# A change to a kernel

A Trainium2 kernel in raw Bass. Each change is traced through the code before it is run; then its result is given, and at the end why.

## The inputs

From the reference program:

~~~python
D_MODEL = 1024
BATCH = 1
SEQ = 512
DEPTH = 2
GRID_W = 64
GLA_HEADS = 4
GLA_DK = 64
GLA_DV = 128
GLA_RANK = 16
GLA_TAU = 16.0
GLA_CHUNK = 64
NA_HEADS = 8
NA_DH = 64
WIN_H = 8
WIN_W = 16
Q_BLOCK_W = 16
K_BLOCK_W = 32
N_EXPERTS = 32
N_GROUPS = 4
EXPERTS_PER_GROUP = N_EXPERTS // N_GROUPS
TOP_K = 2
D_EXPERT = 512
MOE_BLOCK = 128
GLA_QK_W = GLA_HEADS * GLA_DK
GLA_V_W = GLA_HEADS * GLA_DV
NA_W = NA_HEADS * NA_DH
MIX_W = GLA_V_W + NA_W
IN_W = 2 * GLA_QK_W + 2 * GLA_V_W + 2 * GLA_RANK + 3 * NA_W
EPS = 1e-6
NEG = -1e30
kernel_name = "hybrid_gla_natten_grouped_moe_encoder"
_drawn_inputs = setup_inputs
def setup_inputs(seed: int = 0) -> dict:
    key = jax.random.key(seed)
    ks = jax.random.split(key, 20)
    nrm = lambda k, s: jax.random.normal(k, s, jnp.float32)
    D = D_MODEL
    return {
        "x": nrm(ks[0], (BATCH, SEQ, D)),
        "c": nrm(ks[1], (BATCH, D)),
        "w_ada": nrm(ks[2], (DEPTH, D, 6 * D)) * (0.5 * D ** -0.5),
        "b_ada": nrm(ks[3], (DEPTH, 6 * D)) * 0.02,
        "attn_norm": 1.0 + 0.05 * nrm(ks[4], (DEPTH, D)),
        "ffn_norm": 1.0 + 0.05 * nrm(ks[5], (DEPTH, D)),
        "w_in": nrm(ks[6], (DEPTH, D, IN_W)) * D ** -0.5,
        "gla_gate_w": nrm(ks[7], (DEPTH, 2, GLA_RANK, GLA_QK_W)) * GLA_RANK ** -0.5,
        "gla_gate_b": 0.1 * nrm(ks[8], (DEPTH, 2, GLA_QK_W)),
        "gla_out_norm": 1.0 + 0.05 * nrm(ks[9], (DEPTH, GLA_DV)),
        "na_q_norm": 1.0 + 0.05 * nrm(ks[10], (DEPTH, NA_DH)),
        "na_k_norm": 1.0 + 0.05 * nrm(ks[11], (DEPTH, NA_DH)),
        "na_rpb": 0.02 * nrm(ks[12], (DEPTH, NA_HEADS, 2 * WIN_H - 1, 2 * WIN_W - 1)),
        "w_out": nrm(ks[13], (DEPTH, MIX_W, D)) * MIX_W ** -0.5,
        "router_w": nrm(ks[14], (D, N_EXPERTS)) * D ** -0.5,
        "router_b": 0.01 * nrm(ks[15], (N_EXPERTS,)),
        "w1": nrm(ks[16], (DEPTH, N_EXPERTS, D, D_EXPERT)) * D ** -0.5,
        "w3": nrm(ks[17], (DEPTH, N_EXPERTS, D, D_EXPERT)) * D ** -0.5,
        "w2": nrm(ks[18], (DEPTH, N_EXPERTS, D_EXPERT, D)) * D_EXPERT ** -0.5,
    }
def setup_inputs(seed=0):
    import zlib
    import numpy as np
    out = dict(_drawn_inputs(seed))
    spreads = {}
    factors = {'na_q_norm': 8.0, 'na_k_norm': 4.388, 'na_rpb': 8.0}
    for name, (base, spread) in spreads.items():
        noise = np.random.default_rng([zlib.crc32(name.encode()), seed]).standard_normal(out[name].shape)
        drawn = base * np.exp(spread * noise) if base else spread * noise
        out[name] = __import__('jax').numpy.asarray(drawn.astype(out[name].dtype))
    for name, factor in factors.items():
        out[name] = (out[name] * factor).astype(out[name].dtype)
    return out
~~~

## The kernel

This version passes the check below. Parts that the changes do not touch are left out, as marked.

~~~python
from contextlib import ExitStack
import concourse.bass as bass
from concourse import mybir
F32 = mybir.dt.float32
I32 = mybir.dt.int32
ALU = mybir.AluOpType
ACT = mybir.ActivationFunctionType
AX = mybir.AxisListType.X
P = 128
T = 512
D = 1024
L = 2
KD = D // P
TT = T // P
ROWS, COLS = 8, 64
# ... lines 16 to 23 left out
NEG = -1e30
TAU_INV = 1.0 / 16.0
# ... lines 26 to 28 left out
RPB_PAD = 16
KEY_AT = [0, 1, 3, 4]
RPB_OFF = [0, -8, -8, -16]
MASK_OF = [0, 1, 1, 2]
# ... lines 33 to 45 left out
    def at(self, l, n):
        assert self.first + n > 0
        return l * self.per + self.first + n
def tile_plan():
    t = [(("x", 1, tt, h), "ad"[h]) for tt in range(TT) for h in range(2)]
    t += [(("q", d), "a") for d in range(2)] + [(("ada", 0), "d"), (("ada", 0, 1), "d")]
    t += [(("k", d), "a") for d in range(2)] + [(("ada", 1), "d"), (("lf",), "a")]
    t += [(("v", 0, c), "a") for c in range(3)] + [(("ada", 2), "d"), (("v", 0, 3), "a")]
# ... lines 54 to 59 left out
    t += [(("ada", 3), "d"), (("ada", 3, 1), "d")] + [(("g", h), "a") for h in range(2)]
    t += [(("U", s), "d") for s in range(TT - 1)]
    t += [(("P", 7, c), "a") for c in range(TT)] + [(("g", h), "a") for h in range(2, 4)]
    fill = [[("kn", 0)], [("kn", 1)], [("kn", 2)], [("kn", 3)], [("vf", 0)],
            [("vf", 1), ("vt", 0, 0), ("vt", 0, 1)],
            [("ada", 4), ("vf", 2), ("vt", 1, 0), ("vt", 1, 1), ("vf", 3), ("vt", 2, 0), ("vt", 2, 1), ("vt", 3, 0),
             ("vt", 3, 1)]]
    who = {"kn": "d", "ada": "d", "kms": "a", "vf": "a", "vt": "a"}
    for n, lev in enumerate(LEVELS):
        for c in range(TT):
            t += [(("P", lev, c), "d")]
            t += [(("kms", n - 1), "a")] if c == 1 and 1 <= n <= 4 else []
        t += [(k, who[k[0]]) for k in fill[n]]
    for pre in ("qn", "o"):
# ... lines 74 to 85 stand in the diff
        elif kind == "x":
            t += [(("x", 2, at[0], h), "ad"[h]) for h in range(2)]
        else:
            t += [((kind, *at), "d")]
    t += [(("rank",), "d"), (("over",), "d"), (("slot",), "d"), (("slot2",), "d"), (("experts",), "d")]
    return t
def build(nc, A):
    plan = tile_plan()
    index = {key: n for n, (key, _) in enumerate(plan)}
    taken, seen = {}, {"a": 0, "d": 0}
    side = {("kn", i): 6 + i % 2 for i in range(4)}
# ... lines 97 to 99 left out
    mean_of = {"kn": "kms", "qn": "qms", "o": "oms"}
    def taken_at(key):
        if key[0] in mean_of:
            return index[(mean_of[key[0]], key[1])] + 0.5
        if key[0] == "S" and key[1] % 2 and key[2] == 0:
            return index[("S", key[1] - 1, 1)] + 0.5
        return index[key]
    order = sorted(plan, key=lambda e: taken_at(e[0]))
    for key, who in order:
        seen[who] += 1
        taken[key] = (who, seen[who])
    with ExitStack() as ctx:
        def sb(name, shape, dt=F32):
            return ctx.enter_context(nc.sbuf_tensor(name, shape, dt))
# ... lines 114 to 124 left out
        ident = sb("ident", [P, P])
# ... lines 126 to 129 left out
        after = sb("after", [P, P])
        before = sb("before", [P, P])
# ... lines 132 to 144 left out
        mx = sb("mx", [P, 2, 4])
        nmx = sb("nmx", [P, 2, 4])
        sm = sb("sm", [P, 2, 4])
        rsm = sb("rsm", [P, 2, 4])
# ... lines 149 to 183 left out
        qn = flat[:, 8192:8192 + 2048].rearrange("p (d t) -> p d t", d=4)
# ... lines 185 to 195 left out
        bm = [bm_early[:, h, :, :] for h in range(4)] + [bm_late[:, u, :, :] for u in range(2)]
        v_tm = z(2048).rearrange("p (c n) -> p c n", c=TT)
        sg = z(2048).rearrange("p (h n) -> p h n", h=4)
        assert Z == 6 * 4096
        cat = hT
# ... lines 201 to 205 left out
        P_sb = pool_a[:, 0:4096].rearrange("p (u c n) -> p u c n", u=4, c=4)
        PT_sb = pool_a[:, 4096:6144].rearrange("p (u c n) -> p u c n", u=2, c=4)
# ... lines 208 to 214 left out
        kn = pool_b[:, 0:2048].rearrange("p (d t) -> p d t", d=4)
        vn = pool_b[:, 2048:5632].rearrange("p (n f) -> p n f", n=7)
# ... lines 217 to 247 left out
        bank = [ctx.enter_context(nc.psum_tensor(f"bank{i}", [P, 512], F32)) for i in range(8)]
# ... lines 249 to 251 left out
        tile_ready = sig("tile_ready", len(plan))
        act_took = sig("act_took", seen["a"])
        dve_took = sig("dve_took", seen["d"])
# ... lines 255 to 285 left out
        cat_g = sig("cat_g", 1)
        bm_done = sig("bm_done", 8)
        smax_done, sexp_done = sig("smax_done", 8), sig("sexp_done", 8)
        prob_done = sig("prob_done", 8)
        on_done = sig("on_done", 4)
        cat_n = sig("cat_n", 4)
# ... lines 292 to 321 left out
        def pass_on(eng):
            eng.sem_inc(passed[id(eng)].s, 1)
# ... lines 324 to 328 left out
        def free_bank(pe, l, key):
            held = held_before(key)
            if held is not None:
                who, count = taken[held]
                took = act_took if who == "a" else dve_took
                pe.wait_ge(took.s, took.at(l, count))
            return bank_of(key)
# ... lines 336 to 340 left out
        def ap_of(v, off, dims):
            return bass.AP(tensor=v.tensor, offset=v.offset + off, ap=[v.ap[0]] + dims)
# ... lines 343 to 359 left out
        def _(sp):
# ... lines 361 to 376 left out
            for l in range(L):
# ... lines 378 to 382 left out
                def ada(m):
# ... lines 384 to 409 left out
                sp.wait_ge(tile_ready.s, tile_ready.at(l, index[("qn", 3)] + 1))
# ... lines 411 to 480 left out
        def _(pe):
            def mm(out, lhsT, rhs, start, stop):
                return nc.tensor.matmul(out, lhsT, rhs, start=start, stop=stop, skip_group_check=True)
# ... lines 484 to 501 left out
            for l in range(L):
                def norm_transposes(which, tt):
# ... lines 504 to 507 left out
                    for h in range(2):
                        out = free_bank(pe, l, ("x", which, tt, h))
                        for k in range(4):
                            rows = xn[0][tt] if which == 1 else x_sb[:, tt, :]
                            src = rows.rearrange("p (n k) -> p k n", k=KD)[:, 4 * h + k, :]
                            last = nc.tensor.transpose(out[:, k * P:(k + 1) * P], src, ident[:, :])
                        last.then_inc(tile_ready.s, 1)
                def hT_ready(which, tt):
                    pe.wait_ge(act_took.s, act_took.at(l, taken[("x", which, tt, 0)][1]))
                    pe.wait_ge(dve_took.s, dve_took.at(l, taken[("x", which, tt, 1)][1]))
# ... lines 518 to 520 left out
                def feature_tile(key, w, col):
# ... lines 522 to 524 left out
                    last.then_inc(tile_ready.s, 1)
                def token_tile(key, w, tokens):
# ... lines 527 to 529 left out
                    last.then_inc(tile_ready.s, 1)
                def ada_tile(n):
                    out = free_bank(pe, l, ("ada", n))
                    pe.wait_ge(ada_used.s, ada_used.at(l, 4 * (n + 1)))
                    if n in (0, 3):
                        mm(out[:, :], ones[:, :], acc[:, 0:512], True, True).then_inc(tile_ready.s, 1)
                        out = free_bank(pe, l, ("ada", n, 1))
                        mm(out[:, :], ones[:, :], acc[:, 512:1024], True, True).then_inc(tile_ready.s, 1)
                    else:
                        sum_chunk(out).then_inc(tile_ready.s, 1)
# ... lines 540 to 556 left out
                last.then_inc(tile_ready.s, 1)
# ... lines 558 to 563 left out
                pe.wait_ge(act_took.s, act_took.at(l, taken[("lf",)][1]))
                pe.wait_ge(gatew_in.s, gatew_in.at(l, 112))
                for c in range(TT):
                    out = free_bank(pe, l, ("z", c))
                    mm(out[:, :], lfx[:, c * P:(c + 1) * P], gatew[:, :], True, True).then_inc(tile_ready.s, 1)
# ... lines 569 to 572 left out
                for r in range(2):
                    for d in range(2):
# ... lines 575 to 578 left out
                        last.then_inc(tile_ready.s, 1)
                for c in range(2, 4):
                    token_tile(("v", 1, c), w, lambda k: hT[:, k, c * P:(c + 1) * P])
                for c in range(TT):
                    out = free_bank(pe, l, ("kx", c))
                    mm(out[:, 0:256], after[:, :], la[:, c, 0:256], True, True)
                    mm(out[:, 256:512], before[:, :], la[:, c, 256:512], True, True).then_inc(tile_ready.s, 1)
# ... lines 586 to 589 left out
                    last.then_inc(tile_ready.s, 1)
# ... lines 591 to 594 left out
                for s in range(TT - 1):
# ... lines 596 to 601 left out
                    last.then_inc(tile_ready.s, 1)
                def mean_tile(key, n, weights):
                    out = free_bank(pe, l, key)
                    pe.wait_ge(sq_done.s, sq_done.at(l, n + 1))
                    mm(out[:, :], weights[:, :], sq[:, n % 2, :], True, True).then_inc(tile_ready.s, 1)
                def level_tiles(lev, kv, qv, mean_of=None):
                    for m in range(2):
                        outs = [free_bank(pe, l, ("P", lev, 2 * m + half)) for half in range(2)]
                        for n in range(4):
                            at = (n % 2) * T + (2 * m + n // 2) * P
                            for half in range(2):
                                rows = slice(64 * half, 64 * half + 64)
                                last = mm(outs[half][:, n * P:(n + 1) * P], kv[rows, at:at + P], qv[rows, at:at + P],
                                          True, True)
                                if n == 3:
                                    last.then_inc(tile_ready.s, 1)
# ... lines 618 to 623 left out
                for n, lev in enumerate(LEVELS):
# ... lines 625 to 628 left out
                    while done < len(plan) and plan[done][0][0] in FILLERS:
                        key = plan[done][0]
                        if key[0] == "kn":
                            feature_tile(key, piece(6 + key[1] // 2), (key[1] % 2) * P)
                        elif key[0] == "ada":
# ... lines 634 to 636 left out
                        else:
                            out = free_bank(pe, l, key)
                            pe.wait_ge(act_took.s, act_took.at(l, taken[("vf", key[1])][1]))
                            for n7 in range(4 * key[2], min(4 * key[2] + 4, 7)):
                                last = nc.tensor.transpose(out[:, (n7 % 4) * P:(n7 % 4 + 1) * P],
                                                           ekx[:, key[1] % 2, n7 * 64:n7 * 64 + P], ident[:, :])
                            last.then_inc(tile_ready.s, 1)
                        done += 1
                for i, ms in ((0, None), (1, 0), (2, 1), (3, 2), (None, 3)):
                    if i is not None:
                        feature_tile(("qn", i), piece(10 + i // 2), (i % 2) * P)
# ... lines 648 to 653 stand in the diff
                    if i is not None:
                        out = free_bank(pe, l, ("o", i))
                        for c in range(TT):
                            o = out[:, c * P:(c + 1) * P]
                            mm(o, v_tm[:, c, i * P:(i + 1) * P], amat[:, c, i, :], True, False)
                            last = mm(o, st[:, c, i * P:(i + 1) * P], qd[:, i, c * P:(c + 1) * P], False, True)
# ... lines 660 to 702 stand in the diff
                def ranks(half):
                    out = bank_of(("rank",))
                    pe.wait_ge(mask_done.s, mask_done.at(l, half + 1))
                    at = 64 * half
                    mm(out[:, at:at + 64], before[:, :], mask[:, at:at + 64], half == 0, half == 1)
                    mm(out[:, at + 32:at + 64], ones[:, :], mask[:, at:at + 32], False, True)
                    if half == 0:
                        mm(out[:, 64:128], ones[:, :], R["first"][:, 0:64], False, False)
                    for tt in (2 * half, 2 * half + 1):
                        last = mm(out[0:NE, 160:161], mask[:, tt * NE:(tt + 1) * NE], ones[:, 0:1], False, tt == TT - 1)
                    return last
                for kind, *at in TAIL:
                    if kind == "y":
                        for m in range(at[1], at[2]):
                            pe.wait_ge(wo_in[m].s, wo_in[m].at(l, 16))
                            token_tile(("y", m, at[0]), wo_w[m], lambda k: cat[:, k, at[0] * P:(at[0] + 1) * P])
                    elif kind == "cv":
                        out = free_bank(pe, l, ("cv",))
                        pe.wait_ge(cv_in.s, cv_in.at(l, 1))
                        mm(out[:, 0:NE], ones[:, :], rwB_sum, True, True).then_inc(tile_ready.s, 1)
# ... lines 723 to 726 left out
                    else:
# ... lines 728 to 732 left out
                        last.then_inc(tile_ready.s, 1)
                ranks(1).then_inc(tile_ready.s, 1)
# ... lines 735 to 738 left out
                mm(out[:, NE:NE + 1], nov, ones[0:NE, 0:1], True, True).then_inc(tile_ready.s, 1)
# ... lines 740 to 743 left out
                last.then_inc(tile_ready.s, 1)
# ... lines 745 to 747 left out
                last.then_inc(tile_ready.s, 1)
# ... lines 749 to 752 left out
                mm(out[:, 0:NBLK], expert_of[0:64, :], ident[0:64, 0:NBLK], True, True).then_inc(tile_ready.s, 1)
                def turn(u, t, rnd):
# ... lines 755 to 757 left out
                    for k in range(KD):
                        src = xg[:, u, :].rearrange("p (n k) -> p k n", k=KD)[:, k, :]
# ... lines 760 to 773 left out
                def turn_g(t):
                    pe.wait_ge(blk["g_done"].s, turns(t))
                    pe.wait_ge(blk["gTs_done"].s, turns(t, 1))
                    for q in range(2):
                        src = sil[:, 256:512].rearrange("p (n q) -> p q n", q=2)[:, q, :]
# ... lines 779 to 813 left out
        def _(act):
# ... lines 815 to 819 left out
            F = nc.scalar.activation
# ... lines 821 to 824 left out
            F(ctmp[:, :], c_sb[:, :], ACT.Exp, scale=-1.0).then_inc(c_act.s, 1)
# ... lines 826 to 840 left out
            for l in range(L):
# ... lines 842 to 850 left out
                def tile(key):
                    return ready(act, l, key)
                def shift(tt):
                    b = tile(("x", 1, tt, 0))
                    for k in range(4):
                        last = F(hT[:, k, tt * P:(tt + 1) * P], b[:, k * P:(k + 1) * P], ACT.Identity,
                                 bias=B1[:, k:k + 1], scale=A1[:, k:k + 1])
                    last.then_inc(act_took.s, 1)
                def squares_of(which, tt):
                    src, at = (x_new if which == 1 else x_mid), 4 * (which - 1) + tt
                    act.wait_ge(src.s, l * TT + tt + 1)
                    link(l, F(flat[:, 8192:9216] if which == 1 else pool_a[:, 0:1024], x_sb[:, tt, :], ACT.Square,
                              accum_out=ssq[:, at:at + 1]))
# ... lines 864 to 871 left out
                def take_x(tt):
                    b = tile(("x", 2, tt, 0))
                    F(hT[:, 0:4, tt * P:(tt + 1) * P], b[:, :].rearrange("p (k n) -> p k n", k=4), ACT.Copy
                      ).then_inc(act_took.s, 1)
                def score_exp(half):
                    act.wait_ge(dve_took.s, dve_took.at(l, taken[("lg", 2 * half + 1)][1]))
                    at = slice(64 * half, 64 * half + 64)
                    F(R["score"][:, at], R["score"][:, at], ACT.Exp, scale=-1.0).then_inc(route_exp.s, 1)
                for tt in range(TT):
                    squares_of(1, tt), root_of(1, tt)
                if l == 0:
                    for l0 in range(L):
# ... lines 884 to 886 left out
                        for half in range(2):
                            rows = slice(64 * half, 64 * half + 64)
                            act.dma_start(par_all[rows, l0, 17:18], vec(A["na_q_norm"][l0], 1)).then_inc(par_in.s, 16)
                            act.dma_start(par_all[rows, l0, 18:19], vec(A["na_k_norm"][l0], 1)).then_inc(par_in.s, 16)
# ... lines 891 to 895 left out
                for d in range(2):
                    b = tile(("q", d))
                    for half in range(2):
                        for r in range(2):
                            F(q_all[64 * r:64 * r + 64, 2 * d + half, :], b[64 * half:64 * half + 64, :], ACT.Copy,
                              scale=0.125)
                    F(qT[:, d * T:(d + 1) * T], b[:, :], ACT.Copy, scale=0.125).then_inc(act_took.s, 1)
                for d in range(2):
                    b = tile(("k", d))
                    F(kT[:, d * T:(d + 1) * T], b[:, :], ACT.Copy).then_inc(act_took.s, 1)
                b = tile(("lf",))
                act.wait_ge(dve_took.s, dve_took.at(l, taken[("ada", 0)][1]))
                F(lfx[0:96, :], b[0:96, :], ACT.Copy).then_inc(act_took.s, 1)
                def take_v(m, c0, c1):
                    for c in range(c0, c1):
                        b = tile(("v", m, c))
                        F(v_tm[:, c, m * 256:(m + 1) * 256], b[:, 0:256], ACT.Copy).then_inc(act_took.s, 1)
                def take_gate(h):
                    b = tile(("g", h))
                    F(sg[:, h, :], b[:, :], ACT.Copy).then_inc(act_took.s, 1)
                take_v(0, 0, TT)
                for c in range(TT):
# ... lines 918 to 923 left out
                    F(t1, t1, ACT.Ln, bias=one_c[:, 0:1]).then_inc(ln_done.s, 1)
                take_v(1, 0, 2)
                for r in range(2):
                    for d in range(2):
                        b = tile(("b", r, d))
                        F(bT[:, r, d * T:(d + 1) * T], b[:, :], ACT.Copy).then_inc(act_took.s, 1)
                act.wait_ge(act_took.s, act_took.at(l, taken[("b", 1, 1)][1]))
                take_v(1, 2, TT)
                for c in range(TT):
# ... lines 933 to 935 left out
                    F(ekx[:, c % 2, :], b[:, :], ACT.Exp, scale=TAU_INV).then_inc(act_took.s, 1)
                for r in range(2):
                    to = slice(64 * r, 64 * r + 64)
                    for half in range(2):
                        rows = slice(64 * half, 64 * half + 64)
# ... lines 941 to 943 left out
                        last = F(dec[to].rearrange("p (d e) c -> p e d c", e=2)[:, half, :, :], ends, ACT.Exp,
                                 scale=TAU_INV)
                last.then_inc(dec_done.s, 1)
                def level_exp(n):
                    act.wait_ge(diff_q.s, diff_q.at(l, n + 1))
                    F(eq, eq, ACT.Exp, scale=TAU_INV).then_inc(exp_q.s, 1)
                    act.wait_ge(diff_k.s, diff_k.at(l, n + 1))
                    F(k_lev[n % 2], k_lev[n % 2], ACT.Exp, scale=TAU_INV).then_inc(exp_k.s, 1)
                take_gate(0), take_gate(1)
                level_exp(0)
                for c in range(TT):
                    b = tile(("P", 7, c))
                    F(amat_of(c), b[:, :].rearrange("p (c d i) -> p c d i", c=2, d=2), ACT.Copy
                      ).then_inc(act_took.s, 1)
                take_gate(2), take_gate(3)
                def squares(key, n):
                    b = tile(key)
                    if n >= 2:
                        ms = {"kn": "kms", "qn": "qms", "o": "oms"}
                        prev = [(a, i) for a in ("kn", "qn", "o") for i in range(4)][n - 2]
                        act.wait_ge(tile_ready.s, tile_ready.at(l, index[(ms[prev[0]], prev[1])] + 1))
                    F(sq[:, n % 2, :], b[:, :], ACT.Square).then_inc(sq_done.s, 1)
                def scales(key, n):
                    b = tile(key)
                    if n >= 2:
                        prev = [(a, i) for a in ("kn", "qn", "o") for i in range(4)][n - 2]
                        act.wait_ge(dve_took.s, dve_took.at(l, taken[prev][1]))
                    F(rt[:, n % 2, :], b[:, :], ACT.Ln, bias=eps_c[:, 0:1],
                      scale=1.0 if n < 8 else 1.0 / 128).then_inc(act_took.s, 1)
                    act.wait_ge(act_took.s, act_took.at(l, taken[key][1]))
                    F(rt[:, n % 2, :], rt[:, n % 2, :], ACT.Exp, scale=-0.5).then_inc(rt_done.s, 1)
                level_exp(1)
                for n, lev in enumerate(LEVELS):
                    if n < 5:
                        level_exp(n + 2)
                    if n == 6:
                        act.wait_ge(tile_ready.s, tile_ready.at(l, index[("P", LEVELS[5], TT - 1)] + 1))
                        link(l, F(sg_exp, sg[:, :, :], ACT.Exp, scale=-1.0))
                        link(l, F(sg_exp, sg_exp, ACT.Ln, bias=one_c[:, 0:1]))
                        F(sg_exp, sg_exp, ACT.Exp, scale=-1.0).then_inc(gexp_done.s, 1)
                    at = index[("P", lev, TT - 1)] + 1
                    while plan[at][0][0] in FILLERS:
                        key = plan[at][0]
                        at += 1
                        if key[0] == "kn":
                            squares(key, key[1])
                        elif key[0] != "ada":
                            b = tile(key)
                            f = key[1]
                            if key[0] == "vf":
                                if f >= 2:
                                    act.wait_ge(tile_ready.s, tile_ready.at(l, index[("vt", f - 2, 1)] + 1))
                                F(ekx[:, f % 2, :].rearrange("p (c r) -> p r c", r=ROWS),
                                  b[:, :].rearrange("p (r c) -> p r c", c=COLS), ACT.Copy).then_inc(act_took.s, 1)
                            else:
                                n0, n1 = 4 * key[2], min(4 * key[2] + 4, 7)
                                F(vn[:, n0:n1, f * P:(f + 1) * P],
                                  b[:, 0:(n1 - n0) * P].rearrange("p (n f) -> p n f", f=P), ACT.Copy
                                  ).then_inc(act_took.s, 1)
                    if n < 4:
                        scales(("kms", n), n)
                act.wait_ge(st_done.s, st_done.at(l, 1))
                act.wait_ge(tile_ready.s, tile_ready.at(l, index[("vt", 3, 1)] + 1))
                for h in range(8):
# ... lines 1008 to 1038 stand in the diff
                score_exp(0)
                take_x(2), store_rows(2)
                squares_of(2, 3), take_x(3), root_of(2, 3)
                score_exp(1)
                store_rows(3)
                act.wait_ge(counted.s, counted.at(l, 1))
                rounds0, more = reg_counts(act)
                t0 = rounds0 * 3
                def up_exp(u, t):
                    act.wait_ge(blk["up_ready"].s, turns(t))
                    act.wait_ge(blk["g_done"].s, turns(t, 1))
                    F(sil[:, 0:256], bank[2 + u][:, 0:256], ACT.Exp, scale=-1.0).then_inc(blk["up_exp"].s, 1)
                def take(t):
                    act.wait_ge(blk["gT_ready"].s, turns(t))
                    act.wait_ge(blk["y_ready"].s, turns(t, 1))
                    F(gTs, bank[1][:, 0:256], ACT.Copy).then_inc(blk["gTs_done"].s, 1)
# ... lines 1055 to 1068 left out
        def _(dve):
# ... lines 1070 to 1075 left out
            n0 = [0]
            def link0(ins):
                n0[0] += 1
                ins.then_inc(cstep.s, 1)
                dve.wait_ge(cstep.s, n0[0])
# ... lines 1081 to 1157 left out
            for l in range(L):
                steps[0] = 0
                def step(ins):
                    link(l, ins)
                def tile(key):
                    return ready(dve, l, key)
                def scaled(which, tt):
                    c0 = 4 * (which - 1) + tt
                    dve.wait_ge(rstd_done.s, rstd_done.at(l, c0 + 1))
                    if which == 1 and tt >= 2:
                        dve.wait_ge(tile_ready.s, tile_ready.at(l, index[("x", which, tt - 2, 1)] + 1))
# ... lines 1169 to 1208 left out
                dve.wait_ge(tile_ready.s, tile_ready.at(l, index[("x", 1, TT - 1, 1)] + 1))
                V.memset(lfx[96:97, :], 1.0)
                ada_chunk(0)
                b = tile(("ada", 0))
                V.tensor_copy(g1_bc[:, 0:512], b[:, :]).then_inc(dve_took.s, 1)
                V.tensor_copy(g1_bc[:, 512:1024], ready(dve, l, ("ada", 0, 1))[:, :]).then_inc(dve_took.s, 1)
                ada_chunk(1)
                b = tile(("ada", 1))
# ... lines 1217 to 1219 left out
                b = tile(("ada", 2))
# ... lines 1221 to 1224 left out
                for c in range(TT):
# ... lines 1226 to 1229 left out
                    dve.wait_ge(dve_took.s, dve_took.at(l, taken[("z", c)][1]))
# ... lines 1231 to 1239 left out
                dve.wait_ge(act_took.s, act_took.at(l, taken[("b", 1, 1)][1]))
                level_diff(0)
                for c in range(TT):
                    b = tile(("kt", c))
                    dve.wait_ge(act_took.s, act_took.at(l, taken[("kx", c)][1]))
# ... lines 1245 to 1247 left out
                    dve.wait_ge(dve_took.s, dve_took.at(l, taken[("kt", c)][1]))
# ... lines 1249 to 1253 left out
                for s in range(TT - 1):
                    b = tile(("U", s))
                    for r, c, to in ((0, s, s + 1), (1, TT - 1 - s, TT - 2 - s)):
                        rows = slice(64 * r, 64 * r + 64)
# ... lines 1258 to 1266 left out
                    dve.wait_ge(dve_took.s, dve_took.at(l, taken[("U", s)][1]))
                V.tensor_tensor(qd[:, :, :], qd[:, :, :], q_all, ALU.mult).then_inc(st_done.s, 1)
                dve.wait_ge(st_done.s, st_done.at(l, 1))
                def level_q(n):
                    dve.wait_ge(exp_q.s, exp_q.at(l, n + 1))
                    if n >= 2:
                        dve.wait_ge(tile_ready.s, tile_ready.at(l, index[("P", LEVELS[n - 2], TT - 1)] + 1))
# ... lines 1274 to 1278 left out
                    b = tile(("kn", i))
# ... lines 1280 to 1286 left out
                for n, lev in enumerate(LEVELS):
                    if n < 6:
                        level_q(n + 1)
                    for c in range(TT):
                        b = tile(("P", lev, c))
                        if n == 0:
                            dve.wait_ge(act_took.s, act_took.at(l, taken[("P", 7, c)][1]))
# ... lines 1294 to 1299 left out
                    dve.wait_ge(dve_took.s, dve_took.at(l, taken[("P", lev, TT - 1)][1]))
                    at = index[("P", lev, TT - 1)] + 1
                    while plan[at][0][0] in FILLERS:
                        key = plan[at][0]
                        at += 1
                        if key[0] == "ada":
# ... lines 1306 to 1311 left out
                def query_tile(i):
                    b = tile(("qn", i))
                    dve.wait_ge(rt_done.s, rt_done.at(l, 4 + i + 1))
                    V.scalar_tensor_tensor(
                        out=ap_of(qn[:, i, :], T - 1, [[-1, ROWS], [-ROWS, COLS]]),
                        in0=b[:, :].rearrange("p (r c) -> p r c", c=COLS), scalar=qscale[:, 0:1],
                        in1=rt[:, i % 2, :].rearrange("p (r c) -> p r c", c=COLS), op0=ALU.mult, op1=ALU.mult
                    ).then_inc(dve_took.s, 1)
                step(V.tensor_scalar(qscale[:, :], par[:, 17:18], 0.125, None, ALU.mult))
                for i in range(4):
                    query_tile(i)
                    if i == 0:
                        dve.wait_ge(gexp_done.s, gexp_done.at(l, 1))
                    last = V.tensor_tensor(sg[:, i, :], sg[:, i, :], sg_exp[:, i, :], ALU.mult)
                    if i == 0:
                        ada_sum(22, 23)
                last.then_inc(gate_done.s, 1)
                b = tile(("ada", 5))
# ... lines 1330 to 1367 stand in the diff
                    tmp = pool_c[:, (m % 2) * 256:(m % 2 + 1) * 256]
                    V.tensor_tensor(tmp, b[:, 0:256], g1_bc[:, cols], ALU.mult).then_inc(dve_took.s, 1)
                    dve.wait_ge(dve_took.s, dve_took.at(l, taken[("y", m, tt)][1]))
                    last = V.tensor_tensor(x_sb[:, tt, cols], x_sb[:, tt, cols], tmp, ALU.add)
                    if m == 3:
                        last.then_inc(x_mid.s, 1)
                def v4(a, half):
                    return a[:, 64 * half:64 * half + 64].rearrange("p (t g e) -> p (t g) e", g=NG, e=EG)
                def te(a):
                    return a.rearrange("p (t e) -> p t e", e=NE)
# ... lines 1378 to 1389 left out
                def choose(half):
                    at = slice(64 * half, 64 * half + 64)
# ... lines 1392 to 1427 left out
                for kind, *at in TAIL:
# ... lines 1429 to 1431 left out
                    elif kind == "cv":
                        b = tile(("cv",))
                        V.tensor_copy(cvec, b[:, 0:NE]).then_inc(dve_took.s, 1)
                        dve.wait_ge(dve_took.s, dve_took.at(l, taken[("cv",)][1]))
# ... lines 1436 to 1462 left out
                dve.wait_ge(dve_took.s, dve_took.at(l, taken[("rank",)][1]))
# ... lines 1464 to 1563 left out
                def gate_y(u, t):
                    dve.wait_ge(blk["y_ready"].s, turns(t))
                    dve.wait_ge(blk["y_free"].s, turns(t, 3))
                    for nh in range(2):
                        rows = slice(64 * nh, 64 * nh + 64)
# ... lines 1569 to 1596 left out
        def _(pool):
            G_ = nc.gpsimd
            n0 = [0]
# ... lines 1600 to 1624 left out
            for l in range(L):
# ... lines 1626 to 1628 left out
                        pool.wait_ge(tile_ready.s, tile_ready.at(l, index[("P", LEVELS[n - 2], TT - 1)] + 1))
# ... lines 1630 to 1638 left out
                pool.wait_ge(tile_ready.s, tile_ready.at(l, index[("P", 0, TT - 1)] + 1))
                for h in range(8):
# ... lines 1641 to 1644 left out
                    for m in range(3):
                        src = ap_of(gtab[:, h, :], RPB_PAD - 8 * m, [[1, 32], [31, ROWS]])
# ... lines 1647 to 1714 left out
~~~

## The check

Each version is built for the chip and then run in the instruction-level simulator with its race detector on. The run must end, and the outputs must be finite and agree with the reference within bounds. A version can fail by a data race, a semaphore race, a deadlock, NaN or inf, wrong values, a read of memory that it has not written, or a refusal by the build. The simulator fills memory that was never written with NaN and refuses most reads of bytes that still belong to an earlier tile. The race detector takes semaphore waits and drains, with what follows from them, as order. Queue order serves between TensorE's matmuls and transposes, except in the row-tile case below; on another engine it does not order a compute instruction's write after an earlier compute instruction's read, whatever the distance. It also counts as data races, when nothing orders them, two engines on one PSUM bank and 32-partition quadrant, reads included; two matmuls from different row tiles of one tiling mode into one bank and quadrant; and two Pool instructions in which different Q7 cores both read or both write the same 16 partitions, the cores being counted from each operand's start partition. A wait on an engine's compute instruction covers its earlier compute instructions. Most reads of SBUF or PSUM bytes last written under another tensor's name are refused, padding included.

## Change 1, to the kernel above

~~~diff
--- before.py
+++ after.py
@@ -74,12 +74,13 @@
         ms = pre[0] + "ms"
         t += [((pre, 0), "d"), ((pre, 1), "d"), ((ms, 0), "a")]
         t += [((pre, 2), "d"), ((ms, 1), "a"), ((pre, 3), "d"), ((ms, 2), "a"), ((ms, 3), "a")]
-        t += [(("ada", 5), "d")] if pre == "qn" else []
-    for d in range(5):
-        if d < 4:
-            t += [(("S", 2 * d + r, i), "d") for i in range(2) for r in range(2)]
-        if d >= 1:
-            t += [(("PT", 2 * d - 2 + r, i), "a") for r in range(2) for i in range(2)]
+        t += [(("ada", 5), "d")] + [(("S", r, i), "d") for i in range(2) for r in range(2)] if pre == "qn" else []
+    for d in range(4):
+        if d in (1, 2):
+            t += [(("S", 2 * d + 2 + r, i), "d") for i in range(2) for r in range(2)]
+        t += [(("PT", 2 * d + r, i), "a") for r in range(2) for i in range(2)]
+        if d == 0:
+            t += [(("S", 2 + r, i), "d") for i in range(2) for r in range(2)]
     for kind, *at in TAIL:
         if kind == "y":
             t += [(("y", m, at[0]), "d") for m in range(at[1], at[2])]
@@ -648,6 +649,43 @@
                     if ms is not None:
                         mean_tile(("qms", ms), 4 + ms, mean64)
                 ada_tile(5)
+                def scores(n):
+                    pe.wait_ge(dve_took.s, dve_took.at(l, taken[("qn", n)][1]))
+                    for i in range(2):
+                        outs = [free_bank(pe, l, ("S", 2 * n + r, i)) for r in range(2)]
+                        for cb in (2 * i, 2 * i + 1):
+                            q0 = T - P * (cb + 1)
+                            for r in range(2):
+                                rows = slice(64 * r, 64 * r + 64)
+                                last = mm(outs[r][:, (cb % 2) * 256:(cb % 2 + 1) * 256], qn[rows, n, q0:q0 + P],
+                                          kn[rows, n, KEY_AT[cb] * 64:KEY_AT[cb] * 64 + 256], True, True)
+                                if cb % 2:
+                                    last.then_inc(tile_ready.s, 1)
+                def turned(n):
+                    for g in (2 * n, 2 * n + 1):
+                        pe.wait_ge(prob_done.s, prob_done.at(l, g + 1))
+                        for i in range(2):
+                            out = free_bank(pe, l, ("PT", g, i))
+                            for cb in (2 * i, 2 * i + 1):
+                                for half in range(2):
+                                    last = nc.tensor.transpose(
+                                        out[:, (cb % 2) * 256 + half * P:(cb % 2) * 256 + (half + 1) * P],
+                                        P_sb[:, g % 4, cb, half * P:(half + 1) * P], ident[:, :])
+                            last.then_inc(tile_ready.s, 1)
+                def heads_out(d):
+                    pe.wait_ge(act_took.s, act_took.at(l, taken[("PT", 2 * d + 1, 1)][1]))
+                    if d >= 2:
+                        pe.wait_ge(cat_n.s, cat_n.at(l, d - 1))
+                    for cb in range(4):
+                        q0 = T - P * (cb + 1)
+                        for half in range(2):
+                            for r in range(2):
+                                g = 2 * d + r
+                                last = mm(bank[6 + d % 2][64 * r:64 * r + 64, q0:q0 + P],
+                                          vn[:, KEY_AT[cb] + 2 * half, g * 64:(g + 1) * 64],
+                                          PT_sb[:, r, cb, half * P:(half + 1) * P], half == 0, half == 1)
+                    last.then_inc(on_done.s, 1)
+                scores(0)
                 pe.wait_ge(dve_took.s, dve_took.at(l, taken[("P", 0, TT - 1)][1]))
                 pe.wait_ge(st_done.s, st_done.at(l, 1))
                 for i, ms in ((0, None), (1, 0), (2, 1), (3, 2), (None, 3)):
@@ -660,43 +698,11 @@
                         last.then_inc(tile_ready.s, 1)
                     if ms is not None:
                         mean_tile(("oms", ms), 8 + ms, ones)
-                for n in range(6):
-                    if n < 4:
-                        pe.wait_ge(dve_took.s, dve_took.at(l, taken[("qn", n)][1]))
-                        for i in range(2):
-                            outs = [free_bank(pe, l, ("S", 2 * n + r, i)) for r in range(2)]
-                            for cb in (2 * i, 2 * i + 1):
-                                q0 = T - P * (cb + 1)
-                                for r in range(2):
-                                    rows = slice(64 * r, 64 * r + 64)
-                                    last = mm(outs[r][:, (cb % 2) * 256:(cb % 2 + 1) * 256], qn[rows, n, q0:q0 + P],
-                                              kn[rows, n, KEY_AT[cb] * 64:KEY_AT[cb] * 64 + 256], True, True)
-                                    if cb % 2:
-                                        last.then_inc(tile_ready.s, 1)
-                    if n >= 2:
-                        d = n - 2
-                        pe.wait_ge(act_took.s, act_took.at(l, taken[("PT", 2 * d + 1, 1)][1]))
-                        if d >= 2:
-                            pe.wait_ge(cat_n.s, cat_n.at(l, d - 1))
-                        for cb in range(4):
-                            q0 = T - P * (cb + 1)
-                            for half in range(2):
-                                for r in range(2):
-                                    g = 2 * d + r
-                                    last = mm(bank[6 + d % 2][64 * r:64 * r + 64, q0:q0 + P],
-                                              vn[:, KEY_AT[cb] + 2 * half, g * 64:(g + 1) * 64],
-                                              PT_sb[:, r, cb, half * P:(half + 1) * P], half == 0, half == 1)
-                        last.then_inc(on_done.s, 1)
-                    for g in (2 * n - 2, 2 * n - 1) if 1 <= n < 5 else ():
-                        pe.wait_ge(prob_done.s, prob_done.at(l, g + 1))
-                        for i in range(2):
-                            out = free_bank(pe, l, ("PT", g, i))
-                            for cb in (2 * i, 2 * i + 1):
-                                for half in range(2):
-                                    last = nc.tensor.transpose(
-                                        out[:, (cb % 2) * 256 + half * P:(cb % 2) * 256 + (half + 1) * P],
-                                        P_sb[:, g % 4, cb, half * P:(half + 1) * P], ident[:, :])
-                            last.then_inc(tile_ready.s, 1)
+                turned(0)
+                scores(1)
+                for n in (2, 3):
+                    scores(n), heads_out(n - 2), turned(n - 1)
+                heads_out(2), turned(3), heads_out(3)
                 pe.wait_ge(cat_g.s, cat_g.at(l, 1))
                 pe.wait_ge(cat_n.s, cat_n.at(l, 4))
                 mask = R["mask"]
@@ -1008,31 +1014,40 @@
                     src = bass.AP(tensor=rpb_pad.tensor, offset=rpb_pad[l][h * RPB_W:h * RPB_W + 1].offset,
                                   ap=[[1, 16], [31, 8], [1, 265]])
                     act.dma_start(gtab[:, h, :], src).then_inc(gtab_in.s, 16)
+                def exps(h):
+                    act.wait_ge(smax_done.s, smax_done.at(l, h + 1))
+                    for cb in range(4):
+                        last = F(P_sb[:, h % 4, cb, :], P_sb[:, h % 4, cb, :], ACT.Exp,
+                                 bias=nmx[:, h % 2, cb:cb + 1], accum_out=sm[:, h % 2, cb:cb + 1])
+                    last.then_inc(sexp_done.s, 1)
+                def take_turned(g):
+                    for i in range(2):
+                        b = tile(("PT", g, i))
+                        F(PT_sb[:, g % 2, 2 * i:2 * i + 2, :].rearrange("p c n -> p (c n)"), b[:, :], ACT.Copy
+                          ).then_inc(act_took.s, 1)
+                def take_out(d):
+                    act.wait_ge(on_done.s, on_done.at(l, d + 1))
+                    src = ap_of(bank[6 + d % 2][:, :], T - 1, [[-1, ROWS], [-ROWS, COLS]])
+                    F(cat[:, 4 + d, :].rearrange("p (r c) -> p r c", c=COLS), src, ACT.Copy).then_inc(cat_n.s, 1)
                 for pre, n0 in (("qn", 4), ("o", 8)):
                     ms = pre[0] + "ms"
-                    squares((pre, 0), n0), squares((pre, 1), n0 + 1)
+                    if pre == "o":
+                        squares((pre, 0), n0), exps(0), squares((pre, 1), n0 + 1), exps(1)
+                    else:
+                        squares((pre, 0), n0), squares((pre, 1), n0 + 1)
                     for i in range(4):
                         scales((ms, i), n0 + i)
                         if i < 2:
                             squares((pre, i + 2), n0 + i + 2)
-                for h in range(11):
+                take_turned(0), take_turned(1)
+                exps(2), exps(3)
+                for h in range(4, 10):
                     if h < 8:
-                        act.wait_ge(smax_done.s, smax_done.at(l, h + 1))
-                        for cb in range(4):
-                            last = F(P_sb[:, h % 4, cb, :], P_sb[:, h % 4, cb, :], ACT.Exp,
-                                     bias=nmx[:, h % 2, cb:cb + 1], accum_out=sm[:, h % 2, cb:cb + 1])
-                        last.then_inc(sexp_done.s, 1)
-                    if 2 <= h < 10:
-                        g = h - 2
-                        for i in range(2):
-                            b = tile(("PT", g, i))
-                            F(PT_sb[:, g % 2, 2 * i:2 * i + 2, :].rearrange("p c n -> p (c n)"), b[:, :], ACT.Copy
-                              ).then_inc(act_took.s, 1)
-                    if h >= 4 and h % 2 == 0:
-                        d = (h - 4) // 2
-                        act.wait_ge(on_done.s, on_done.at(l, d + 1))
-                        src = ap_of(bank[6 + d % 2][:, :], T - 1, [[-1, ROWS], [-ROWS, COLS]])
-                        F(cat[:, 4 + d, :].rearrange("p (r c) -> p r c", c=COLS), src, ACT.Copy).then_inc(cat_n.s, 1)
+                        exps(h)
+                    take_turned(h - 2)
+                    if h % 2 == 0:
+                        take_out((h - 4) // 2)
+                take_out(3)
                 squares_of(2, 0), root_of(2, 0), take_x(0)
                 squares_of(2, 1), root_of(2, 1), store_rows(0), take_x(1)
                 squares_of(2, 2), root_of(2, 2), store_rows(1)
@@ -1330,38 +1345,46 @@
                 step(own_column(b[:, 0:256], A1[:, :], step))
                 V.scalar_tensor_tensor(out=A1[:, :], in0=A1[:, :], scalar=1.0, in1=par[:, 8:16], op0=ALU.add,
                                        op1=ALU.mult).then_inc(dve_took.s, 1)
-                for i in range(4):
+                def score_head(h):
+                    dve.wait_ge(bm_done.s, bm_done.at(l, h + 1))
+                    for cb in range(4):
+                        if cb % 2 == 0:
+                            b = tile(("S", h, cb // 2))
+                            pass_on(dve)
+                        last = V.tensor_tensor_reduce(
+                            out=P_sb[:, h % 4, cb, :], in0=b[:, (cb % 2) * 256:(cb % 2 + 1) * 256],
+                            in1=bm[h % 6][:, MASK_OF[cb], :], scale=1.0, scalar=3.0 * NEG,
+                            op0=ALU.add, op1=ALU.max, accum_out=mx[:, h % 2, cb:cb + 1])
+                        if cb % 2:
+                            last.then_inc(dve_took.s, 1)
+                    dve.wait_ge(dve_took.s, dve_took.at(l, taken[("S", h, 1)][1]))
+                    V.tensor_scalar(nmx[:, h % 2, :], mx[:, h % 2, :], -1.0, None, ALU.mult
+                                    ).then_inc(smax_done.s, 1)
+                def divide(g):
+                    dve.wait_ge(sexp_done.s, sexp_done.at(l, g + 1))
+                    step(V.reciprocal(rsm[:, g % 2, :], sm[:, g % 2, :]))
+                    for cb in range(4):
+                        last = V.tensor_scalar(P_sb[:, g % 4, cb, :], P_sb[:, g % 4, cb, :],
+                                               rsm[:, g % 2, cb:cb + 1], None, ALU.mult)
+                    last.then_inc(prob_done.s, 1)
+                def gated(i):
                     b = tile(("o", i))
                     dve.wait_ge(rt_done.s, rt_done.at(l, 8 + i + 1))
                     V.scalar_tensor_tensor(out=cat[:, i, :], in0=b[:, :], scalar=par[:, 16:17], in1=rt[:, i % 2, :],
                                            op0=ALU.mult, op1=ALU.mult).then_inc(dve_took.s, 1)
                     dve.wait_ge(dve_took.s, dve_took.at(l, taken[("o", i)][1]))
-                    last = V.tensor_tensor(cat[:, i, :], cat[:, i, :], sg[:, i, :], ALU.mult)
-                last.then_inc(cat_g.s, 1)
-                for h in range(9):
+                    return V.tensor_tensor(cat[:, i, :], cat[:, i, :], sg[:, i, :], ALU.mult)
+                score_head(0), score_head(1)
+                divide(0)
+                gated(0)
+                divide(1)
+                gated(1), gated(2)
+                gated(3).then_inc(cat_g.s, 1)
+                for h in range(2, 9):
                     if h < 8:
-                        dve.wait_ge(bm_done.s, bm_done.at(l, h + 1))
-                        for cb in range(4):
-                            if cb % 2 == 0:
-                                b = tile(("S", h, cb // 2))
-                                pass_on(dve)
-                            last = V.tensor_tensor_reduce(
-                                out=P_sb[:, h % 4, cb, :], in0=b[:, (cb % 2) * 256:(cb % 2 + 1) * 256],
-                                in1=bm[h % 6][:, MASK_OF[cb], :], scale=1.0, scalar=3.0 * NEG,
-                                op0=ALU.add, op1=ALU.max, accum_out=mx[:, h % 2, cb:cb + 1])
-                            if cb % 2:
-                                last.then_inc(dve_took.s, 1)
-                        dve.wait_ge(dve_took.s, dve_took.at(l, taken[("S", h, 1)][1]))
-                        V.tensor_scalar(nmx[:, h % 2, :], mx[:, h % 2, :], -1.0, None, ALU.mult
-                                        ).then_inc(smax_done.s, 1)
-                    if h >= 1:
-                        g = h - 1
-                        dve.wait_ge(sexp_done.s, sexp_done.at(l, g + 1))
-                        step(V.reciprocal(rsm[:, g % 2, :], sm[:, g % 2, :]))
-                        for cb in range(4):
-                            last = V.tensor_scalar(P_sb[:, g % 4, cb, :], P_sb[:, g % 4, cb, :],
-                                                   rsm[:, g % 2, cb:cb + 1], None, ALU.mult)
-                        last.then_inc(prob_done.s, 1)
+                        score_head(h)
+                    if h >= 3:
+                        divide(h - 1)
                 def add_y(m, tt):
                     b = tile(("y", m, tt))
                     cols = slice(m * 256, (m + 1) * 256)
~~~

### Trace

1. The hunks in order, no judgement.
 - `tile_plan`: the S tiles of heads 0 and 1 move behind `("ada", 5)`, before the o tiles. The later order is PT 0,1; S 2,3; S 4,5; PT 2,3; S 6,7; PT 4,5; PT 6,7. This touches `index`, `taken` and the banks.
 - PE, first hunk: `scores`, `turned` and `heads_out` become functions, and `scores(0)` runs before the o tiles.
 - PE, second hunk: the old loop over n becomes an explicit sequence of calls.
 - ACT: `exps(0)` and `exps(1)` sit among the squares of o, and the rest of the loop is restaged. It touches `P_sb`, `sm`, `nmx`, `PT_sb` and banks 6/7.
 - DVE: `score_head(0)`, `score_head(1)`, `divide(0)` and `divide(1)` are woven around `gated(i)`. It touches `mx`, `nmx`, `rsm`, `P_sb` and `cat`.

2. Does the PE issue in plan order? After `ada_tile(5)`, `scores(0)` makes S(0,0), S(1,0), S(0,1), S(1,1), and the plan loops i outside r, the same order. Then come the o tiles. Next are `turned(0)` = PT(0,*), PT(1,*), and `scores(1)` = S 2,3. The plan's d=0 gives PT 0,1 and then S 2,3. For n=2: S 4,5, `heads_out(0)`, PT 2,3; the plan's d=1 agrees. For n=3: S 6,7, then PT 4,5; d=2 agrees. Finally PT 6,7. Every `tile_ready` target matches.

3. Does the DVE take in the order of `taken`? `taken_at` puts (S,1,0) after (S,0,1) and each o after its oms. The order is S00, S01, S10, S11, o0..o3, S20... The DVE runs `score_head(0), score_head(1)`, `gated(0)`..`gated(3)`, then heads 2 to 7. `divide` does not touch `dve_took`. ACT takes oms0..oms3, then PT 0 to 7 in rising order. Both match.

4. Can the o phase lock up? The assignment of banks is in left-out lines; `side` at 6 and 7 suggests a ring of six, used here as a working reading. S00, S10, S01, S11 would fall on the banks of qn2, qms1, qn3, qms2, all taken without S. o0 and o1 need qms3 and ada5. oms0, o2, oms1, o3 need S00, S10, S01, S11. Heads 0 and 1 are reduced with only `bm_done` and the S tiles; `score_head(1)` writes `nmx` slot 1 and waits for no exp. oms2 needs o0, and oms3 needs o1.

5. Can ACT close a cycle there? ACT runs squares(o0), exps(0), squares(o1), exps(1), scales(oms0), squares(o2), scales(oms1), squares(o3), scales(oms2), scales(oms3). scales(oms2) waits for o0 to be taken. `gated(0)` follows `divide(0)`, which needs sexp_done 1, already given, and rt_done 9 from scales(oms0). scales(oms3) waits for o1. `gated(1)` follows `divide(1)`, with sexp_done 2 given before scales(oms0). No cycle.

6. Does `bm_done` 1 hang on later work? The printed Pool wait before its loop is `index[("P", 0, TT - 1)] + 1`, earlier than the S tiles. The waits inside its loop are left out. Reuse of `bm[0]` starts at head 6, past the heads that moved most.

7. The later pipeline under the same ring. S21, S31, S40, S50 need PT00, PT01, PT10, PT11, which ACT takes before exps(2). S41 and S51 need S20 and S30. DVE reaches heads 2 and 3 after `gated(3)` with no exp in between, because `divide(2)` waits until h=3. PT30 needs S40: `score_head(4)` follows `divide(2)`, given by exps(2). PT31 needs S50: head 5 follows `divide(3)`, given by exps(3). S61 and S71 need PT20 and PT21, taken after exps(4). `heads_out(1)` needs PT(3,1): exps(5) precedes it on ACT and needs only head 5. PT50 and PT51 need S60 and S70; head 7 follows `divide(5)`, given by exps(5). `divide(6)` and `divide(7)` need exps(6) and exps(7), which precede `take_turned(4)` and `take_turned(5)`. The last, `heads_out(3)`, needs cat_n 2, from `take_out(1)`. It ends.

8. Is `P_sb[h % 4]` overwritten while read? Head 4 writes slot 0 after waiting for S(4,0), issued on PE after `turned(0)`, and a wait on that tile covers the earlier transposes of slots 0 and 1. S(6,0) follows `turned(1)`, for slots 2 and 3. Within a head, exp waits `smax_done` and divide waits `sexp_done`.

9. The small slots. `score_head(2)` rewrites `nmx[:, 0]`; `divide(0)` waited for sexp_done 1. Head 3 has `divide(1)` before it. Head 4 follows `divide(2)`, head 5 follows `divide(3)`. `exps(2)` rewrites `sm[:, 0]` after smax_done 3, attached behind `divide(0)`. `rsm` slot 0 is rewritten by `divide(2)`; the `step` wait of `divide(1)` and the `dve_took` waits of heads 2 and 3 cover the reads of `divide(0)`.

10. `PT_sb[g % 2]`: `take_turned(2)` waits for PT(2,0), issued behind `heads_out(0)`, which read both slots. PT(4,0) follows `heads_out(1)` and PT(6,0) follows `heads_out(2)`. Closed for both slots.

11. Banks 6/7: `heads_out(2)` waits cat_n 1 and `heads_out(3)` waits cat_n 2, so the evacuations are finished. If an o tile sat there, would `heads_out(0)` meet `gated(3)`? PE has passed `scores(2)`, whose S41 needs S20 taken, behind `gated(3)` on DVE. Row tiles: the two heads of `scores` write separate banks, and `heads_out` contracts over all partitions.

12. Does early `P_sb` destroy something the o phase still reads? `P_sb` slots 0 and 1 are `pool_a[:, 0:2048]`. The o matmuls read `v_tm`, `amat`, `st` and `qd`; `gated` reads `rt`, `sg` and `cat`. `v_tm` and `sg` come from `z(2048)`, and `cat = hT`. The homes of `amat`, `st`, `qd`, `sq` and `rt` are left out. Before the change, an S tile implied that the o matmuls were over; now it does not. Level operands or weights in `pool_a` would be safe, since P 0 and the qn tiles precede S on PE. `sg_exp` reads on DVE are covered by the `step` waits at ada 5.

13. Do `scores(0)` operands exist? `qn` slot 0 is waited by `taken[("qn", 0)]`; that count also covers all `kn` writes, earlier on DVE. The removed position lost no wait: P 0 and `st_done` waits still stand before the o tiles. `cat` writes by `gated` follow S tiles, hence all qn reads of `hT`.

14. Weighing: orders, counts and slots close. The riskiest new access is the DVE write of `P_sb[:, 0]` beside the running o matmuls; `v_tm = z(2048)` closes it for v, while for `amat`, `st` and `qd` the deciding lines are left out. If one lies in `pool_a[:, 0:2048]`, a data race comes first. No printed line shows such a fault, so a pass is forecast.

Verdict before the run: it passes the check (chance of passing: 73 in 100).

### Result

The version passed the check. It also gave the right result on a Trainium2 chip.

## Why change 1 passed

A near version deadlocked:

~~~text
DeadlockException: Deadlock detected!
simulate(): machine quiescent with 17 timeline(s) still parked — deadlock:
  Core 0: PE waits for ACT, ACT waits for DVE, DVE waits for PE.
  The program has branches, so an instruction said to be still to come may never run.
  Core 0: PE is stuck at I-2697 (EventSemaphore, just before kernel.py:484): act_took (Sem101) is 61 and must be >= 62. ACT I-5671 (Activation, kernel.py:1026) would add 1, but comes 4 instructions after I-5666, where ACT is stuck; 92 more instructions w
~~~

From that version to this one:

~~~diff
--- before.py
+++ after.py
@@ -77,6 +77,6 @@
         t += [(("ada", 5), "d")] + [(("S", r, i), "d") for i in range(2) for r in range(2)] if pre == "qn" else []
     for d in range(4):
-        if d >= 2:
-            t += [(("S", 2 * d + r, i), "d") for i in range(2) for r in range(2)]
+        if d in (1, 2):
+            t += [(("S", 2 * d + 2 + r, i), "d") for i in range(2) for r in range(2)]
         t += [(("PT", 2 * d + r, i), "a") for r in range(2) for i in range(2)]
         if d == 0:
~~~

The change holds because `tile_plan` lists the tiles in the order in which PE issues them. The deciding rule comes from the code: `free_bank` and each `tile_ready` target are computed from the plan, so an order that differs can make PE wait for the taking of tiles it has not issued.

PE runs `scores(n), heads_out(n - 2), turned(n - 1)` for n = 2 and 3. That is S of heads 4,5, PT 2,3, S 6,7, PT 4,5. The line `if d in (1, 2):` with `("S", 2 * d + 2 + r, i)` gives exactly this. The near version's `if d >= 2:` with `("S", 2 * d + r, i)` put PT 2,3 before S 4,5 and PT 4,5 before S 6,7.

The message shows PE needing `act_took` 62 while it is 61, from the ACT copy in `take_turned`. Likely PE sat in `scores(2)`, asking for a bank whose planned previous holder was a PT tile of head 2 that only the later `turned(1)` produces. ACT stood before that copy, likely in `exps(4)` waiting for `smax_done`. DVE, likely in `score_head(4)`, waited for `tile_ready`. The message confirms the three-engine cycle; the exact tiles are inferred, since `bank_of` and `held_before` are left out.

The trace in hindsight. The forecast was right. Step 2 decided it by matching PE calls to plan entries, and step 7 followed the bank reuse to the end. Steps 4, 7 and 11 rested on a guessed ring of six banks. The near message fits that ring but does not prove it. Step 6 left the waits inside Pool's loop open, and step 12 left the homes of `amat`, `st`, `qd`, `sq` and `rt` open. The passing run shows no hang and no reported race there, without revealing those lines. The correct chip result is a separate run and agrees.

To carry over. When tiles are reordered in a kernel whose bank waits and semaphore targets come from a plan list, compare that list with the producer's issue order tile by tile through the middle trips. Then check that each consumer takes its tiles in the order in which its counts are assigned.
